# Reordering of the opening phase of the first layer: row normalisation, first value and key/query projections, and the split of weight preparation between the Pool and Vector engines

A Trainium2 kernel in Tile, reviewed for correctness before it was run.

## The reference

~~~python
import jax, jax.numpy as jnp
from jax import lax
import numpy as np
D_MODEL = 1024
BATCH = 1
SEQ = 1024
DEPTH = 2
HEAD_DIM = 64
DSW_GROUPS = ((128, 1), (512, 4), (2048, 16))
DSW_HEADS_PER_GROUP = 4
DSW_HEADS = DSW_HEADS_PER_GROUP * len(DSW_GROUPS)
SB_HEADS = D_MODEL // (4 * HEAD_DIM)
W_A = DSW_HEADS * HEAD_DIM
W_B = SB_HEADS * HEAD_DIM
OUT_A = DSW_HEADS_PER_GROUP * HEAD_DIM
OUT_B = W_B
N_IN = 3 * W_A + 3 * W_B + 2 * D_MODEL
BLOCK = 128
D_FF = 2816
CONV_WIDTH = 3
RMS_EPS = 1e-6
kernel_name = "hybrid_dilated_stickbreaking_gated_block"
def rmsnorm(x, g):
    xf = x.astype(jnp.float32)
    y = xf * lax.rsqrt(jnp.mean(xf * xf, axis=-1, keepdims=True) + RMS_EPS)
    return (y * g.astype(jnp.float32)).astype(x.dtype)
def alibi_slopes(n):
    return jnp.asarray(2.0 ** (-8.0 * np.arange(1, n + 1) / n), dtype=jnp.float32)
def dilated_window_attention(q, k, v, slopes, window, dilation):
    B, S, H, hd = q.shape
    W = window // dilation
    L = S // dilation
    nb = -(-L // W)
    Lp = nb * W
    def to_sub(a):
        a = a.reshape(B, L, dilation, H, hd).transpose(0, 2, 3, 1, 4)
        return jnp.pad(a, ((0, 0), (0, 0), (0, 0), (0, Lp - L), (0, 0)))
    def windows(a):
        ap = jnp.pad(to_sub(a), ((0, 0), (0, 0), (0, 0), (W, 0), (0, 0))).reshape(B, dilation, H, nb + 1, W, hd)
        return jnp.concatenate([ap[:, :, :, :-1], ap[:, :, :, 1:]], axis=-2)
    qs = to_sub(q).reshape(B, dilation, H, nb, W, hd)
    kw = windows(k)
    vw = windows(v).astype(jnp.float32)
    scores = jnp.einsum('brhnqc,brhnkc->brhnqk', qs, kw).astype(jnp.float32) * (hd ** -0.5)
    qi = jnp.arange(W)[:, None]
    kj = jnp.arange(2 * W)[None, :]
    delta = qi + W - kj
    key_sub = (jnp.arange(nb) * W - W)[:, None, None] + kj[None]
    valid = (delta >= 0) & (delta <= W) & (key_sub >= 0)
    bias = -slopes[:, None, None, None] * (delta * dilation).astype(jnp.float32)
    scores = jnp.where(valid, scores + bias, -jnp.inf)
    mx = jnp.max(scores, axis=-1, keepdims=True)
    p = jnp.exp(scores - mx)
    den = jnp.sum(p, axis=-1, keepdims=True)
    o = jnp.einsum('brhnqk,brhnkc->brhnqc', p, vw) / den
    lse = (mx + jnp.log(den))[..., 0]
    o = o.reshape(B, dilation, H, Lp, hd)[:, :, :, :L].transpose(0, 3, 1, 2, 4).reshape(B, S, H, hd)
    lse = lse.reshape(B, dilation, H, Lp)[:, :, :, :L].transpose(0, 3, 1, 2).reshape(B, S, H)
    return o, lse
def dilated_mixture(q, k, v):
    B, S = q.shape[:2]
    slopes = alibi_slopes(DSW_HEADS)
    outs, lses = [], []
    for g, (window, dilation) in enumerate(DSW_GROUPS):
        hs = slice(g * DSW_HEADS_PER_GROUP, (g + 1) * DSW_HEADS_PER_GROUP)
        o, lse = dilated_window_attention(q[:, :, hs], k[:, :, hs], v[:, :, hs], slopes[hs], window, dilation)
        outs.append(o)
        lses.append(lse)
    alpha = jax.nn.softmax(jnp.stack(lses, axis=0), axis=0)
    o = jnp.sum(alpha[..., None] * jnp.stack(outs, axis=0), axis=0)
    return o.reshape(B, S, OUT_A).astype(q.dtype)
def stick_breaking_attention(q, k, v):
    B, S, H, hd = q.shape
    nq = S // BLOCK
    scale = hd ** -0.5
    qb = q.reshape(B, nq, BLOCK, H, hd).transpose(1, 0, 3, 2, 4)
    kt = k.transpose(0, 2, 1, 3)
    vt = v.transpose(0, 2, 1, 3).astype(jnp.float32)
    key_pos = jnp.arange(S)
    def block(args):
        q_blk, i = args
        z = jnp.einsum('bhqc,bhkc->bhqk', q_blk, kt).astype(jnp.float32) * scale
        qpos = i * BLOCK + jnp.arange(BLOCK)
        causal = key_pos[None, :] < qpos[:, None]
        log_stay = jnp.where(causal, jax.nn.log_sigmoid(-z), 0.0)
        later = lax.cumsum(log_stay, axis=3, reverse=True) - log_stay
        attn = jnp.where(causal, jnp.exp(jax.nn.log_sigmoid(z) + later), 0.0)
        return jnp.einsum('bhqk,bhkc->bhqc', attn, vt)
    o = lax.map(block, (qb, jnp.arange(nq)))
    return o.transpose(1, 0, 3, 2, 4).reshape(B, S, H * hd).astype(q.dtype)
def causal_depthwise_conv(a, w, b):
    S = a.shape[1]
    ap = jnp.pad(a, ((0, 0), (CONV_WIDTH - 1, 0), (0, 0)))
    y = b
    for i in range(CONV_WIDTH):
        y = y + ap[:, i:i + S] * w[i]
    return y
def setup_inputs(seed: int = 0) -> dict:
    key = jax.random.key(seed)
    ks = jax.random.split(key, 12)
    f32 = jnp.float32
    x = jax.random.normal(ks[0], (BATCH, SEQ, D_MODEL), f32)
    norm1 = 1.0 + 0.05 * jax.random.normal(ks[1], (DEPTH, D_MODEL), f32)
    w_in = jax.random.normal(ks[2], (DEPTH, D_MODEL, N_IN), f32) * D_MODEL ** -0.5
    b_gate = 0.01 * jax.random.normal(ks[3], (DEPTH, 2 * D_MODEL), f32)
    w_br = jax.random.normal(ks[4], (DEPTH, OUT_A + OUT_B, D_MODEL), f32) * OUT_A ** -0.5
    w_o = jax.random.normal(ks[5], (DEPTH, D_MODEL, D_MODEL), f32) * D_MODEL ** -0.5
    norm2 = 1.0 + 0.05 * jax.random.normal(ks[6], (DEPTH, D_MODEL), f32)
    w_up = jax.random.normal(ks[7], (DEPTH, D_MODEL, 2 * D_FF), f32) * D_MODEL ** -0.5
    conv_w = jax.random.normal(ks[8], (DEPTH, CONV_WIDTH, D_FF), f32) * CONV_WIDTH ** -0.5
    conv_b = 0.01 * jax.random.normal(ks[9], (DEPTH, D_FF), f32)
    w_down = jax.random.normal(ks[10], (DEPTH, D_FF, D_MODEL), f32) * D_FF ** -0.5
    norm_f = 1.0 + 0.05 * jax.random.normal(ks[11], (D_MODEL,), f32)
    return {"x": x, "norm1": norm1, "w_in": w_in, "b_gate": b_gate, "w_br": w_br, "w_o": w_o,
            "norm2": norm2, "w_up": w_up, "conv_w": conv_w, "conv_b": conv_b, "w_down": w_down,
            "norm_f": norm_f}
def reference(x, norm1, w_in, b_gate, w_br, w_o, norm2, w_up, conv_w, conv_b, w_down, norm_f):
    B, S, _ = x.shape
    splits = [W_A, 2 * W_A, 3 * W_A, 3 * W_A + W_B, 3 * W_A + 2 * W_B, 3 * W_A + 3 * W_B]
    for l in range(DEPTH):
        h = rmsnorm(x, norm1[l])
        proj = h @ w_in[l]
        qa, ka, va, qb, kb, vb, gate_pre = jnp.split(proj, splits, axis=-1)
        hd4 = lambda t, n: t.reshape(B, S, n, HEAD_DIM)
        o_a = dilated_mixture(hd4(qa, DSW_HEADS), hd4(ka, DSW_HEADS), hd4(va, DSW_HEADS))
        o_b = stick_breaking_attention(hd4(qb, SB_HEADS), hd4(kb, SB_HEADS), hd4(vb, SB_HEADS))
        gates = jax.nn.sigmoid(gate_pre + b_gate[l])
        g_a, g_b = gates[..., :D_MODEL], gates[..., D_MODEL:]
        merged = g_a * (o_a @ w_br[l, :OUT_A]) + g_b * (o_b @ w_br[l, OUT_A:])
        x = x + merged @ w_o[l]
        h2 = rmsnorm(x, norm2[l])
        up = h2 @ w_up[l]
        a, v = up[..., :D_FF], up[..., D_FF:]
        a = causal_depthwise_conv(a, conv_w[l], conv_b[l])
        x = x + (jax.nn.gelu(a, approximate=False) * v) @ w_down[l]
    return rmsnorm(x, norm_f)
_drawn_inputs = setup_inputs
def setup_inputs(seed=0):
    import zlib
    import numpy as np
    out = dict(_drawn_inputs(seed))
    spreads = {}
    factors = {'b_gate': 25.687, 'conv_b': 7.577}
    for name, (base, spread) in spreads.items():
        noise = np.random.default_rng([zlib.crc32(name.encode()), seed]).standard_normal(out[name].shape)
        drawn = base * np.exp(spread * noise) if base else spread * noise
        out[name] = __import__('jax').numpy.asarray(drawn.astype(out[name].dtype))
    for name, factor in factors.items():
        out[name] = (out[name] * factor).astype(out[name].dtype)
    return out
~~~

## The kernel before

This version passed the check below.

Parts that the change does not touch are left out, as marked.

~~~python
from contextlib import nullcontext
import concourse.bass as bass
import concourse.tile as tile
from concourse import mybir
from concourse._compat import with_exitstack
from concourse.masks import make_identity
F32 = mybir.dt.float32
F32R = mybir.dt.float32r
I32 = mybir.dt.int32
BF16 = mybir.dt.bfloat16
AF = mybir.ActivationFunctionType
ALU = mybir.AluOpType
PSUM = bass.MemoryType.PSUM
DRAM = bass.MemoryType.DRAM
P = 128
T = 1024
D = 1024
KD = D // P
HF = 512
DFF = 2816
NF = DFF // P
W_A = 768
OFF_QA, OFF_KA, OFF_VA = 0, W_A, 2 * W_A
OFF_QB, OFF_KB, OFF_VB = 2304, 2560, 2816
OFF_G = 3072
SCALE = 0.125
FAR = 1e30
SLOPES = [2.0 ** (-8.0 * h / 12) for h in range(1, 13)]
EPS = 1e-6
GRP = 2
NRAW = 2
PT = 6
WARM = 3
GROUPS = (2, 2, 3, 4)
READY = 6
ET = mybir.EngineType
SYNC = mybir.DependencyInfo(mybir.DependencyClass.Sync, mybir.DependencyReason.DATA)
NO_SYNC = mybir.DependencyInfo(mybir.DependencyClass.NoSync, mybir.DependencyReason.DATA)
IN_ORDER = {ET.PE, ET.Activation, ET.DVE, ET.Pool}
HEAD = 4
SECOND = 0.35
LOW = 66
RATE = (1.03, 1.17, 1.27, 1.32)
RATE_N = 0.75
RATE_T = 0.58
EARLY = 5
LEAD = 6
LEAD_N = 7
LEAD_T = 3
AHEAD_B = 3
X_AT = (3, 5, 14, 15)
AHEAD = 200
JOIN = 4
SEND = 4
FAR_JOIN = 6
# ... lines 56 to 58 left out
def trunk_kernel(ctx, tc, x, xt, head0, norm1, vecs, w_in, w_br, w_o, w_up, w_down, norm_f, out, depth=None, probe=None):
# ... lines 60 to 63 left out
    cp = ctx.enter_context(tc.tile_pool(name="cp", bufs=1))
    sb = ctx.enter_context(tc.tile_pool(name="sb", bufs=1))
    ps = ctx.enter_context(tc.tile_pool(name="ps", bufs=2, space=PSUM))
    dr = ctx.enter_context(tc.tile_pool(name="dr", bufs=1, space=DRAM))
    ident = cp.tile([P, P], F32, name="ident")
    make_identity(nc, ident)
    ones = cp.tile([P, 1], F32, name="ones")
    pool.memset(ones, 1.0)
    eps = cp.tile([P, 1], F32, name="eps")
    pool.memset(eps, EPS)
    zero = cp.tile([P, 1], F32, name="zero")
    pool.memset(zero, 0.0)
    over = cp.tile([P, 512], BF16, name="over")
    base0 = cp.tile([P, 256], BF16, name="base0")
    base2 = cp.tile([P, 256], BF16, name="base2")
    LAST = {}
    def masks():
        t = [sb.tile([P, 256], F32, tag="pt", bufs=PT, name=f"msk{i}") for i in range(3)]
# ... lines 82 to 87 left out
        rem = sb.tile([P, 256], I32, tag="pt", bufs=PT, name="rem")
        pool.iota(rem, [[-1, 256]], base=256, channel_multiplier=1)
        one = dve.tensor_scalar(rem, rem, 3, None, ALU.bitwise_and)
        tc.add_manual_dep(one.ins, LAST["g0"], NO_SYNC, reason="in turn")
# ... lines 92 to 94 left out
    vec = cp.tile([P, 120], F32, name="vec")
# ... lines 96 to 98 left out
    g0 = cp.tile([P, KD], F32, name="g0")
    xs = [dr.tile([P, KD, HF], F32, name=f"xs{n}") for n in range(2)]
    gs = dr.tile([KD, 2, P, 2, HF], F32, name="gs")
    gd = dr.tile([NF // 2, 7, P, 2, HF], F32, name="gd")
    obd = dr.tile([P, 2, T], F32, name="obd")
    tk = [dr.tile([2, 64, 4, 2, 4, 256], F32, name=f"tk{i}") for i in range(2)]
    tv = [dr.tile([2, 4, P, 2, 256], F32, name=f"tv{i}") for i in range(2)]
    sk = [dr.tile([2, 2, 64, T], F32, name=f"sk{i}") for i in range(4)]
    sq = [dr.tile([2, 2, 64, T], F32, name=f"sq{i}") for i in range(4)]
    sv = [dr.tile([P, n, KD, P], F32, name=f"sv{n}") for n in (4, 2, 2)]
    dn = [dr.tile([4, T], F32, name=f"dn{i}") for i in range(2)]
    fd = dr.tile([4, T], F32, name="fd")
    def bank(tag, name):
        return ps.tile([P, 512], F32, tag=tag, name=name)
    def small(name, dtype=F32):
        return sb.tile([P, 512], dtype, tag="pt", bufs=PT, name=name)
    def big(name, dtype=F32):
        return sb.tile([P, 2, T], dtype, tag="e8", bufs=6, name=name)
    def quarter(name, dtype=F32, c=HF):
        return sb.tile([P, 2048 // c, c], dtype, tag="xa", bufs=4, name=name)
    def split(hi, lo, src, turn=None, behind=None):
        one = act.copy(hi, src)
        if behind:
            tc.add_manual_dep(one.ins, behind[0], NO_SYNC, reason="behind")
        if turn == "is":
            LAST["act"] = one.ins.name
        elif turn == "waits" and "act" in LAST:
            tc.add_manual_dep(one.ins, LAST["act"], NO_SYNC, reason="in turn")
        LAST["hi"] = one.ins.name
        two = dve.tensor_tensor(lo, src, f32(hi), ALU.subtract)
        if behind:
            tc.add_manual_dep(two.ins, behind[1], NO_SYNC, reason="behind")
# ... lines 131 to 133 left out
    def weights(src, cols, place=None):
# ... lines 135 to 137 left out
        for r in range(0, KD, per):
            raw = sb.tile([P, per, cols], F32, tag="wr", bufs=NRAW, name="w_raw")
# ... lines 140 to 142 left out
            else:
                hi = sb.tile([P, per, cols], F32R, tag="wh", bufs=4, name="w_hi")
                lo = sb.tile([P, per, cols], F32R, tag="wl", bufs=4, name="w_lo")
# ... lines 146 to 367 left out
    H = [[None, None], [None, None]]
    def h_part(n, k):
        return H[n][0][:, k, :], H[n][1][:, k, :]
    def new_h(n):
        H[n] = [
            sb.tile([P, KD, HF], F32R, tag=f"hh{n}", name=f"hh{n}"),
            sb.tile([P, KD, HF], F32R, tag=f"hl{n}", name=f"hl{n}"),
        ]
    X = [None, None]
    def xc(n, e, sub=slice(0, HF)):
        return X[n][e // 4][:, e % 4, sub]
    def x_move(n, out):
# ... lines 380 to 398 left out
    ACC = [None, None]
    def norm_add(n, e, first=False):
        if first:
            ACC[n] = sb.tile([P, HF], F32, tag="ql", bufs=2, name="nrm")
# ... lines 403 to 410 left out
    def table(func, after):
        junk = sb.tile([P, 1], F32, tag="junk", name="junk")
        return act.activation(junk, after, func, bias=eps[:, 0:1], scale=0.0)
    S, B = {}, {}
    def kept_f32(n, e):
        i = e % 4
        if n == 0 or e < 2:
            if e % 2 == 0:
                B[n, e] = sb.tile([P, 2, HF], F32, **(dict(tag="ql", bufs=2) if n else dict(tag="p4", bufs=4)), name="b_f32")
# ... lines 420 to 422 left out
        else:
            B[n, e] = sb.tile([P, HF], F32, tag="bias", name="b_f32")
        return B[n, e]
    RAW = {}
# ... lines 427 to 440 left out
    def norm(n, gain, tag, then=None, keep=False, raw=False):
        acc = ACC[n]
        ss = sb.tile([P, 8], F32, tag="ss", bufs=2, name="ss")
# ... lines 444 to 469 left out
    R = {}
    def new_v(name):
        return [sb.tile([P, 4, 4, P], F32R, tag="ql", bufs=2, name=name) for _ in range(2)]
    def values_part(vt, w, ms):
        for m in ms:
# ... lines 475 to 487 left out
            vv = vt[m // 2][:, :, 2 * (m % 2) : 2 * (m % 2) + 2, :]
            one = act.copy(vv[:, :, :, 0:64], ov)
            two = dve.tensor_tensor(vv[:, :, :, 64:128], ov, f32(vv[:, :, :, 0:64]), ALU.subtract)
            LAST["head"] = one.ins.name, two.ins.name
# ... lines 492 to 495 left out
    def keep_kq(c, n, u, hi, lo):
        there = (sq if c else sk)[u // 2][:, :, :, n * HF : (n + 1) * HF]
        for x, src in enumerate((hi, lo)):
            nc.sync.dma_start(there[x].rearrange("s r t -> (s r) t"), f32(src))
    def in_parts(c, scale, hi, lo, x):
        if c:
            one = act.mul(hi, x, scale)
            two = dve.scalar_tensor_tensor(lo, x, scale, f32(hi), ALU.mult, ALU.subtract)
        else:
            one = act.copy(hi, x)
            two = dve.tensor_tensor(lo, x, f32(hi), ALU.subtract)
        return one.ins, two.ins
# ... lines 508 to 542 left out
    def fold(dst, o):
        n = o.shape[-1]
        tmp = small("fold")
        with tc.high_priority(offset=AHEAD):
            act.copy(tmp[0:64, :n], o[64:128, :])
            dve.tensor_tensor(dst, o[0:64, :], tmp[0:64, :n], ALU.add)
    SCANS = []
    def fetch_row(j):
        u, qp = j // 4, 3 - j % 4
        if j == 0:
            R["kv"] = sb.tile([P, 2, T], F32R, tag="xa", bufs=4, name="kv")
            R["slots"] = sb.tile([P, 4, 2, 256], F32R, tag="xa", bufs=4, name="slots")
            one = pool.memset(f32(R["slots"][64:128, :, 1, :]), 0.0)
            tc.add_manual_dep(one.ins, LAST["again"], NO_SYNC, reason="behind")
        t = slice(256 * qp, 256 * qp + 256)
        k, q = (y[u // 2][:, u % 2, :, t] for y in (sk, sq))
        for x in range(2):
# ... lines 560 to 562 left out
    def fetch_values(j):
        u, qp = j // 4, 3 - j % 4
        t = slice(256 * qp, 256 * qp + 256)
        nc.sync.dma_start(f32(R["kv"][:, 1, t]).rearrange("p (b c) -> p b c", c=P), sv[0][:, u, 2 * qp : 2 * qp + 2, :])
    def fetch_whole(v):
        kv = R["kvn", v] = sb.tile([P, 2, T], F32R, tag="xa", bufs=4, name="kv")
# ... lines 569 to 574 left out
    def stick_item(dense, u, qp):
        q, k, v = R["slots"][:, qp], R["kv"][:, 0, :], R["kv"][:, 1, :]
        pr, s = divmod(u, 2)
        rows, st, shared, left = {}, {}, {}, []
        def score(a):
            L = P * (2 * qp + a + 1)
            bt = rows[a] = sb.tile([P, T], F32, tag="p4", bufs=4, name="beta")
            if a == 0:
                st[0] = sb.tile([P, 2, T], F32, tag="xa", bufs=4, name="stay")
            sv = st[0][:, a, :]
            for c1 in range(L, 0, -512):
# ... lines 586 to 589 left out
                with tc.high_priority(offset=AHEAD):
                    act.activation(bt[:, c0:c1], z[:, :w], AF.Sigmoid)
                    last = act.activation(sv[:, c0:c1], z[:, :w], AF.Sigmoid, scale=-1.0)
                    if (u, qp, a, c0) == (3, 0, 1, 0):
                        one = table(AF.Exp, zero[:, 0:1])
                        tc.add_manual_dep(one.ins, last.ins.name, NO_SYNC, reason="behind")
                    if c1 == L:
                        pool.affine_select(bt[:, L - P : L], bt[:, L - P : L], [[-1, P]], ALU.is_gt, 0.0, base=0, channel_multiplier=1)
                (SCANS if c1 == L else left).append((shared, bt, sv, c0, c1, L))
            if a:
# ... lines 600 to 602 left out
        def scans(most):
            while SCANS and most:
# ... lines 605 to 611 left out
                if "dve" in LAST:
                    tc.add_manual_dep(one.ins, LAST["dve"], NO_SYNC, reason="in turn")
# ... lines 614 to 625 left out
        def apply(kb):
# ... lines 627 to 631 left out
            values_on(
                o,
                [(v[:, (kb + j) * P : (kb + j + 1) * P], slice(P if first and j else 0, 256), slice(256 * j, 256 * j + (P if first and j else 256))) for j in range(2)],
                shared[kb],
                first,
# ... lines 637 to 644 left out
    def near_item(dense, pr, s):
        if s == 0:
            R["st0", pr] = sb.tile([P, 2, 2, 8], F32, tag="st0", bufs=2, name="st0")
        if "on" not in R:
            R["on"] = sb.tile([P, 2, T], F32, tag="xa", bufs=4, name="on")
# ... lines 650 to 653 left out
        def score(m):
            if m == 0:
                shared["bias"] = sb.tile([P, 512], F32, tag="bias", name="bias0")
                dve.tensor_scalar(shared["bias"][:, 0:256], base0, SLOPES[slot], None, ALU.mult)
            if m % 2 == 0:
                got[m // 2] = sb.tile([P, T], F32, tag="p4", bufs=4, name="p0")
# ... lines 660 to 667 left out
            for b, c, zz in todo:
                pp = got[b // 4][:, 256 * (b % 4) + c : 256 * (b % 4) + 256]
                nm = st[:, 0, s, b : b + 1]
                dve.tensor_tensor_reduce(pp, zz, shared["bias"][:, c:256], 1.0, 3e38, ALU.add, ALU.min, nm)
                act.activation(pp, pp, AF.Exp, bias=nm, scale=-1.0, accum_out=st[:, 1, s, b : b + 1])
            if m == 3:
                dense.near = slot + 1
# ... lines 675 to 683 left out
        def apply(i, some, n, first, last):
# ... lines 685 to 688 left out
            for kb, bs in some:
                c0, nb = (bs[0] - 4 * n) * P, len(bs) * P
                todo.append((v[:, kb * P : (kb + 1) * P], slice(c0, c0 + nb), slice(w * P, w * P + nb)))
                w += len(bs)
            values_on(o, todo, shared[i], first, last)
            if last:
                fold(on[64 * s : 64 * s + 64, pr, n * HF : (n + 1) * HF], o)
                if s == 1 and n == 1:
                    tp = bank("o", "st0_t")
                    pe.transpose(tp[0:32, 0:P], st.rearrange("p a s b -> p (a s b)"), ident)
                    row = sb.tile([32, P], F32, tag="pt", bufs=PT, name="st0_r")
                    with tc.high_priority(offset=AHEAD):
                        act.copy(row, tp[0:32, 0:P])
                    nc.sync.dma_start(dn[pr].rearrange("c (b p) -> (c b) p", p=P), row)
        micro = []
# ... lines 704 to 719 left out
    def fetch_kq(i):
        if i < 2:
            t = R["kq", i] = sb.tile([P, 2, 3, 256], F32R, tag="xa", bufs=4, name="t_kq")
            pool.memset(f32(t[64:128, :, 2, :]), 0.0)
        t, there = R["kq", i % 2], tk[i // 8][i // 4 % 2, :, i % 4]
        with tc.high_priority(offset=AHEAD):
# ... lines 726 to 731 left out
    def far_item(dense, pr, s, r, share):
        i = 8 * pr + 4 * s + r
        slot = 2 * pr + s
        if s == 0 and r == 0:
            R["st1", pr] = sb.tile([P, 2, 2, 2, 4], F32, tag="st1", bufs=2, name="st1")
# ... lines 737 to 739 left out
        def score():
            if r == 0:
                bias = share["bias"] = sb.tile([P, 2, 256], F32, tag="bias", name="bias1")
# ... lines 743 to 745 left out
            pt = shared["p"] = sb.tile([P, T], F32, tag="p4", bufs=4, name="p1")
# ... lines 747 to 755 left out
            for n in range(2):
# ... lines 757 to 762 left out
                with tc.high_priority(offset=AHEAD):
                    LAST["red"] = dve.tensor_tensor_reduce(pp, zz, bb, 1.0, 3e38, ALU.add, ALU.min, nm).ins.name
                    act.activation(flat, flat, AF.Exp, bias=nm, scale=-1.0, accum_out=st[:, 1, s, n, r : r + 1])
            if (s, r) == (1, 3):
                factors(dense, pr)
# ... lines 768 to 774 left out
        def apply(g):
            if r % 2 == 0 and g == 0:
                share["o"] = bank("o", "o1")
            o, oc, vt = share["o"], 256 * (r % 2), R["v", i][:, g]
            todo = [(vt[:, 0:P], slice(oc, oc + 256), slice(0, 256)), (vt[:, P:256], slice(oc + P, oc + 256), slice(256, 384))]
            values_on(o, todo, shared[g], r % 2 == 0 and g == 0, r % 2 == 1 and g == 1)
            if g == 1:
                dense.applied = i + 1
            if r % 2 == 1 and g == 1:
                if R["ot", pr] is None:
                    R["ot", pr] = sb.tile([P, T], F32, tag="ot", name="ot")
# ... lines 786 to 789 left out
    def near_stats(pr):
        sn = R["sn", pr] = sb.tile([P, 2, 2, 2, 4], F32, tag="sn", bufs=1, name="sn")
        nc.sync.dma_start(sn.rearrange("j a s n r -> j (a s) n r"), tok_view(dn[pr]))
    def factors(dense, pr):
        sn, st = R["sn", pr], R["st1", pr]
        nat, far_ = (t.rearrange("j a s n r -> j a (s n r)") for t in (sn, st))
        w = sb.tile([P, 6, 16], F32, tag="sw", bufs=1, name="sw")
        f = R["f", pr] = sb.tile([P, 2, 2, 2, 4], F32, tag="sf", bufs=1, name="sf")
# ... lines 798 to 814 left out
        if pr == 0:
            R["fx", pr] = [sb.tile([P, T], F32, tag="p4", bufs=4, name="fx") for _ in range(2)]
        def send():
            tp = bank("t", "f_t")
            pe.transpose(tp[0:32, 0:P], fr, ident)
            row = sb.tile([32, P], F32, tag="pt", bufs=PT, name="f_r")
            with tc.high_priority(offset=AHEAD):
                act.copy(row, tp[0:32, 0:P])
            nc.gpsimd.dma_start(fd.rearrange("c (k p) -> (c k) p", p=P), row)
            for a in range(2):
# ... lines 825 to 830 left out
        for a in range(2):
            fx = sb.tile([P, 2, 4, 2, 64], F32, tag="p4", bufs=4, name="fx")
            for s in range(2):
                act.copy(fx[:, :, :, s, :], f[:, a, s, :, :].unsqueeze(3).to_broadcast([P, 2, 4, 64]))
            R["fx", pr].append(fx.rearrange("p n r s c -> p n r (s c)"))
    def join(dense, pr):
        on, ot = R["on"], R["ot", pr]
        def sent(step):
            first, second = R["fx", pr]
            for n in range(2):
                half = slice(n * HF, (n + 1) * HF)
                far = second.rearrange("p (r n j) -> p n r j", r=4, n=2)[:, n]
                mine = on[:, pr, half].rearrange("p (j r) -> p r j", r=4)
# ... lines 844 to 849 left out
                tc.add_manual_dep(one.ins, LAST["dve"], NO_SYNC, reason="in turn")
# ... lines 851 to 872 left out
    def yields(one):
        for k in ("red", "dve"):
            if k in LAST:
                tc.add_manual_dep(one.ins, LAST[k], NO_SYNC, reason="in turn")
    def piece(src, turn=None, behind=None):
        hi = sb.tile([P, 512], F32R, tag="wh", bufs=4, name="w_hi")
        lo = sb.tile([P, 512], F32R, tag="wl", bufs=4, name="w_lo")
        yields(split(hi, lo, src, turn, behind))
        return hi, lo
    def seven(o, w, b, first, last):
        for i, (rh, rl) in enumerate(b):
            c = slice(i * P, (i + 1) * P)
            pe.matmul(o, w[0][:, c], rh, start=(first and i == 0), stop=False, skip_group_check=True)
            pe.matmul(o, w[0][:, c], rl, start=False, stop=False, skip_group_check=True)
# ... lines 887 to 889 left out
    def block_sums(dense, l):
        b12, b22, b11, b21 = (lambda i, n=n, k=k: RAW[n, k][:, i, :] for n in range(2) for k in range(2))
        room = {}
        def free(t, i):
            if i % 2 == 0:
                x = sb.tile([P, 2, HF], F32, tag="p4", bufs=4, name="h_sum")
                room[t, i], room[t, i + 1] = x[:, 0, :], x[:, 1, :]
            return room[t, i]
        def behind(one, eng=1):
            tc.add_manual_dep(one.ins, LAST["head"][eng], NO_SYNC, reason="behind")
        def sum1(i):
            one = dve.tensor_tensor(free(1, i), b12(i), b11(i), ALU.subtract)
            behind(one)
            tc.add_manual_dep(one.ins, LAST["h"], NO_SYNC, reason="behind")
# ... lines 904 to 968 left out
    def pair(dense, l, offs, tiled, put):
# ... lines 970 to 973 left out
        raw = sb.tile([P, 4, 512], F32, tag="ql", bufs=2, name="in_a")
        for c in range(2):
# ... lines 976 to 979 left out
            tc.add_manual_dep(one.ins, LAST["sv"], NO_SYNC, reason="behind")
        a11, a12, a21, a22 = (raw[:, i, :] for i in range(4))
        yield
        def after(one):
            tc.add_manual_dep(one.ins, LAST["pair"], NO_SYNC, reason="behind")
# ... lines 985 to 994 left out
        for dst, src in ((a21, a22), (a11, a12)):
            one = after(dve.tensor_tensor(dst, src, a11, ALU.subtract))
            if "mult" in LAST:
                tc.add_manual_dep(one.ins, LAST["mult"], NO_SYNC, reason="behind")
# ... lines 999 to 1001 left out
        u = sb.tile([P, T], F32, tag="wr", bufs=NRAW, name="u")
# ... lines 1003 to 1007 left out
        with tc.high_priority(offset=AHEAD):
            act.copy(view(u1), grid(pa))
        w7 = piece(a21, "waits")
        yield from seven(pc, w5, S[1], True, True)
        yield
        with tc.high_priority(offset=AHEAD):
            act.copy(view(u5), grid(pc))
        w2 = piece(a12)
        yield from seven(pa, w6, S[2], False, True)
        with tc.high_priority(offset=AHEAD):
            act.copy(view(u2), grid(pa))
        w4 = piece(a22)
        dense.last(0)
# ... lines 1021 to 1046 left out
        with tc.high_priority(offset=AHEAD):
            act.copy(view(last), grid(pa))
        put(1, 1, last)
        yield
    def pair_kq(dense, l, g, pr):
# ... lines 1052 to 1057 left out
        def store(c, n, x, room):
# ... lines 1059 to 1061 left out
            if (c, n) == (1, 1) and "act" in LAST:
                for one, there in zip(names, (LAST["act"], LAST["dve"])):
                    tc.add_manual_dep(one, there, NO_SYNC, reason="in turn")
# ... lines 1065 to 1080 left out
    def pair_v(dense, l, g):
        def turn(c, n, f):
# ... lines 1083 to 1086 left out
            vv = sb.tile([P, 2, 4, P], F32R, tag="ot", name="vv")
            wv = vv.rearrange("p h r c -> p r h c")
            with tc.high_priority(offset=AHEAD):
                act.copy(wv[:, :, :, 0:64], tw)
                dve.tensor_tensor(wv[:, :, :, 64:128], tw, f32(wv[:, :, :, 0:64]), ALU.subtract)
            if g:
# ... lines 1093 to 1114 left out
    def mixer(l, pending):
# ... lines 1116 to 1156 left out
        def branches():
            ob = sb.tile([P, 2, T], F32, tag="xa", bufs=4, name="ob_in")
            nc.sync.dma_start(ob, obd)
            R["ob"] = ob
        def in_two(nm, halves=range(2)):
# ... lines 1162 to 1165 left out
            for n in halves:
                for c in range(2):
                    sl = slice(n * HF, (n + 1) * HF)
                    one = split(hi[:, c, sl], lo[:, c, sl], src[:, c, sl])
                    if nm == "b" and n:
# ... lines 1171 to 1174 left out
        def gate_load(i):
            if i < len(todo):
                n, e = todo[i]
                gt = gts[i] = sb.tile([P, 2, HF], F32, tag="p4", bufs=4, name="gin")
                nc.sync.dma_start(gt, gs[e, n])
        def gate_on(i):
            if i < len(todo):
                n, e = todo[i]
                for ab in range(2):
                    one = act.activation(gts[i][:, ab, :], gts[i][:, ab, :], AF.Sigmoid, bias=bg[:, 0, ab * KD + e : ab * KD + e + 1])
                    if i == 0:
                        tc.add_manual_dep(one.ins, LAST["act"], NO_SYNC, reason="behind")
# ... lines 1187 to 1189 left out
        def branch_in(i):
            if i < len(todo):
                e, wb = todo[i][1], big("br_w", F32R)
                raw = sb.tile([P, 4, 256], F32, tag="wr", bufs=NRAW, name="br_raw")
# ... lines 1194 to 1198 left out
        def merged(n, e, m):
            act.copy(H[n][0][:, e, :], m)
            pool.tensor_tensor(H[n][1][:, e, :], m, f32(H[n][0][:, e, :]), ALU.subtract)
        wo = [wo_chunk(l, n, e) for n in range(2) for e in range(KD)]
        for i in range(3):
# ... lines 1204 to 1214 left out
        for i, ab in order:
            n, e = todo[i]
            sl = slice(n * HF, (n + 1) * HF)
            if i not in seen:
                if e == 0:
# ... lines 1220 to 1225 left out
            gt = gts[i]
            ec = slice((e % 2) * P, (e % 2 + 1) * P)
            o = bank("s" if ab and i < 2 else (("ps", "s"), ("t", "o"))[ab][i // 2 % 2], "br_ps")
            (wh, wl), (xh, xl) = wb[ab], oh["ab"[ab]]
# ... lines 1230 to 1254 left out
    def ffn(l, pending, final):
# ... lines 1256 to 1258 left out
        def new_c(j):
# ... lines 1260 to 1262 left out
            c = sb.tile([P, 2, HF], F32, **(dict(tag="p4", bufs=4) if j % 2 else dict(tag="ot")), name="cv")
# ... lines 1264 to 1267 left out
        def conv(j, u):
            tap, bias = taps(j)
            c = new_c(j)
            act.activation(c, u, AF.Identity, bias=bias, scale=tap[2])
            yield
            dve.scalar_tensor_tensor(c[:, 1:], u[:, 0 : T - 1], tap[1], c[:, 1:], ALU.mult, ALU.add)
# ... lines 1274 to 1277 left out
        def conv_half(j, n, o, halo):
# ... lines 1279 to 1281 left out
            c = C[j][n]
            act.activation(c, o, AF.Identity, bias=bias, scale=tap[2])
            dve.scalar_tensor_tensor(c[:, 1:], o[:, 0 : HF - 1], tap[1], c[:, 1:], ALU.mult, ALU.add)
            dve.scalar_tensor_tensor(c[:, 2:], o[:, 0 : HF - 2], tap[0], c[:, 2:], ALU.mult, ALU.add)
# ... lines 1286 to 1315 left out
        def spill(j, i, src):
            g = sb.tile([P, 2, HF], F32R, tag="p4", bufs=4, name="g")
# ... lines 1318 to 1349 left out
        def up_plain(j, order, turns, extra):
# ... lines 1351 to 1355 left out
            halo = sb.tile([P, 2], F32, tag="halo", bufs=2, name="halo")
# ... lines 1357 to 1382 left out
        def up(j):
            def src(vv):
                return w_up[l][:, vv * DFF + j * P : vv * DFF + (j + 1) * P].rearrange("(k p) n -> p k n", p=P)
            raw = sb.tile([P, 4, 512], F32, tag="ql", bufs=2, name="up_a")
# ... lines 1387 to 1403 left out
            u = sb.tile([P, T], F32, tag="wr", bufs=NRAW, name="u")
# ... lines 1405 to 1407 left out
            yield from seven(pa, w1, half(1, 0), True, True)
            act.copy(u1, pa)
            w7 = piece(a21)
            yield
            yield from seven(pc, w5, S[1], True, True)
            act.copy(u5, pc)
            w2 = piece(a12)
            yield
            yield from seven(pa, w6, S[2], False, True)
            act.copy(u2, pa)
            w4 = piece(a22)
            yield "turn"
# ... lines 1420 to 1450 left out
        def down(box):
# ... lines 1452 to 1457 left out
            def load_raw(g, i, tag):
                q = at[g] + i
                t = sb.tile([P, 2, T], F32, tag="ql", bufs=2, name="wd_raw") if tag == "ql" else big("wd_raw")
                nc.sync.dma_start(t, w_down[l][2 * q * P : (2 * q + 2) * P, :].rearrange("(j p) n -> p j n", p=P))
                raws[g, i] = [t[:, 0, 0:512], t[:, 1, 0:512], t[:, 0, 512:1024], t[:, 1, 512:1024]]
            def load_g():
# ... lines 1464 to 1468 left out
                else:
                    t = sb.tile([P, GROUPS[g], 2, HF], F32R, tag=("hh0", "hl0", "hh1", "hl1")[s % 4], name="gd_in")
# ... lines 1471 to 1479 left out
            def prep_one(s, v, i):
# ... lines 1481 to 1496 left out
                if tag == "p4":
                    w = sb.tile([P, 2, HF], F32R, tag="p4", bufs=4, name="wd")
# ... lines 1499 to 1515 left out
            def product_of(s, e, also=False):
                g, k = flat[s]
                o = banks[k][e]
                c = slice(e * P, (e + 1) * P)
                m = GROUPS[g]
                for i in range(m):
# ... lines 1522 to 1615 left out
    def leave(rest, last):
        ss = sb.tile([P, 8], F32, tag="ss", bufs=2, name="ss")
        fs = sb.tile([P, 8], F32, tag="ss", bufs=2, name="fs")
        add = sb.tile([P, 6, 16], F32, tag="sw", bufs=1, name="add")[:, 0, :]
        ys = [sb.tile([P, 4, D], F32, tag=tag, name="y") for tag in ("hh0", "hl0")]
# ... lines 1621 to 1627 left out
        def first_half():
            act.activation(ss[:, 0:4], totals(0), AF.Sqrt, bias=eps[:, 0:1], scale=1.0 / D)
            dve.reciprocal(fs[:, 0:4], ss[:, 0:4])
            yield
# ... lines 1632 to 1641 left out
        def across(c):
            rb = bank("o", "nrm_b")
            pe.transpose(rb[:, 0:P], fs[:, 4 + c : 5 + c].to_broadcast([P, P]), ident)
            y = ys[1][:, c, HF:D].rearrange("p (e t) -> p e t", e=4)
            scale = rb[:, 0:P].rearrange("p (a t) -> p a t", a=1).to_broadcast([P, 4, P])
            dve.tensor_tensor(y, X[1][1][:, :, c * P : (c + 1) * P], scale, ALU.mult)
            nc.sync.dma_start(out[2][:, c], y)
        def features():
# ... lines 1650 to 1653 left out
        def tokens(c):
            t = slice(c * P, (c + 1) * P)
            o = bank(("ps", "s")[c % 2], "f_ps")
            for d in range(4):
# ... lines 1658 to 1669 left out
            act.activation(small("sq"), o, AF.Square, accum_out=add[:, 4 + c : 5 + c])
            act.activation(ss[:, 4 + c : 5 + c], add[:, 4 + c : 5 + c], AF.Sqrt, bias=add[:, c : c + 1], scale=1.0 / D)
            f = fs[:, 4 + c : 5 + c]
            dve.reciprocal(f, ss[:, 4 + c : 5 + c])
# ... lines 1674 to 1678 left out
            for h in range(2 if c == 3 else 1):
                part_ = slice(h * 256, (h + 1) * 256) if c == 3 else slice(0, HF)
                dve.scalar_tensor_tensor(y[:, part_], o[:, part_], f, gain[:, part_], ALU.mult, ALU.mult)
                nc.sync.dma_start(there[:, part_], y[:, part_])
# ... lines 1683 to 1692 left out
    def first(dense):
        g_raw = sb.tile([KD, P], F32, tag="ot", name="g_raw")
        nc.scalar.dma_start(g_raw, norm1[0].rearrange("(c p) -> c p", p=P))
        gb = [bank("o", "gb") for _ in range(2)]
        ss = [sb.tile([P, 8], F32, tag="ss", bufs=2, name="ss") for _ in range(2)]
# ... lines 1698 to 1701 left out
        def load(i):
            xr.append(sb.tile([P, T], F32, tag="p4", bufs=4, name="xr"))
            nc.sync.dma_start(xr[i], xin[i * P : (i + 1) * P, :])
        def weights_in(r):
            there = head0[:, 0 : 256 * KD].rearrange("p (k n) -> p k n", n=256)
            nc.sync.dma_start(raw[:, r : r + 2, :], there[:, r : r + 2, :])
        load(0)
        weights_in(0)
        weights_in(2)
        load(1)
        weights_in(4)
        weights_in(6)
        load(2)
        load(3)
        wp = bank("t", "warm")
        def fill(n):
            for _ in range(n):
                pe.matmul(wp[:, 0:P], ident, ident, start=True, stop=True)
        def turned(src, tag):
# ... lines 1721 to 1723 left out
            return [tp.rearrange("p (e t) -> p e t", e=4) for tp in got]
        def square(i):
            act.activation(scaled[:, i, :] if i < 2 else xr[i], xr[i], AF.Square, accum_out=ss[i // 4][:, i % 4 : i % 4 + 1])
        def roots(a, b):
            s = ss[a // 4][:, a % 4 : b % 4 or 4]
            act.activation(s, s, AF.Sqrt, bias=eps[:, 0:1], scale=1.0 / D)
        def factors(a, b):
            n = b - a
# ... lines 1732 to 1734 left out
        def scale_rows(i):
            for h in range(2):
                hd = slice(h * HF, (h + 1) * HF)
                dve.scalar_tensor_tensor(scaled[:, i, hd], xr[i][:, hd], factor(i), gb[h], ALU.mult, ALU.mult)
        wv, w_parts = [], {}
        def weights_hi(r, copy=act.copy):
            hi = sb.tile([P, 2, 256], F32R, tag="wh", bufs=4, name="w_hi")
            lo = sb.tile([P, 2, 256], F32R, tag="wl", bufs=4, name="w_lo")
            copy(hi, raw[:, r : r + 2, :])
            wv.extend((hi[:, i, :], lo[:, i, :]) for i in range(2))
            w_parts[r] = hi, lo
        def weights_lo(r, eng=dve):
            hi, lo = w_parts[r]
            eng.tensor_tensor(lo, raw[:, r : r + 2, :], f32(hi), ALU.subtract)
        def place(i, h):
            return (y[:, 4 * h : 4 * h + 4, i * P : (i + 1) * P] for y in H[0])
        def rows_hi(i, tp, h):
            act.copy(next(place(i, h)), tp[h])
        def rows_lo(i, tp, h):
            hi, lo = place(i, h)
            dve.tensor_tensor(lo, tp[h], f32(hi), ALU.subtract)
        def values(todo, ks, begin=False, end=False):
            for k in ks:
                for i, (o, t) in enumerate(todo):
# ... lines 1759 to 1764 left out
                    pe.matmul(to, hl, wv[k][0], start=False, stop=(end and k == KD - 1 and t % 2 == 1), skip_group_check=True)
        def values_out(m, o, low):
            ov = o.rearrange("p (j h c) -> p h j c", j=2, h=4)
            vv = vt[m // 2][:, :, 2 * (m % 2) : 2 * (m % 2) + 2, :]
            if low:
                one = dve.tensor_tensor(vv[:, :, :, 64:128], ov, f32(vv[:, :, :, 0:64]), ALU.subtract)
                LAST["head"] = LAST["pair"], one.ins.name
            else:
                LAST["pair"] = act.copy(vv[:, :, :, 0:64], ov).ins.name
        def keep_v(h):
            LAST["sv"] = nc.sync.dma_start(sv[0][:, :, 4 * h : 4 * h + 4, :], f32(vt[h])).ins.name
# ... lines 1776 to 1786 left out
        raw_h(0)
        square(0)
        roots(0, 1)
        factors(0, 1)
        weights_hi(0)
# ... lines 1792 to 1794 left out
        tp0 = turned(scaled[:, 0, :], "s")
        fill(1)
        weights_lo(0)
        new_h(0)
        rows_hi(0, tp0, 0)
        rows_lo(0, tp0, 0)
        rows_hi(0, tp0, 1)
        weights_lo(2)
        square(1)
        rows_lo(0, tp0, 1)
        roots(1, 2)
        weights_hi(4, pool.tensor_copy)
        weights_lo(4, pool)
        weights_hi(6, pool.tensor_copy)
        weights_lo(6, pool)
        factors(1, 2)
        scale_rows(1)
        vt = new_v("vb")
        o1, o2 = bank("ps", "v_ps"), bank("ps", "v_ps")
        late = quarter("x_late").rearrange("p a (b c) -> p (a b) c", c=2 * P)
        for h in range(2):
            nc.sync.dma_start(late[:, 4 * h : 4 * h + 4, :], x_first(0, 2 * P, HF)[:, 4 * h : 4 * h + 4, :])
        kq_raw = quarter("kq_raw")
        nc.sync.dma_start(kq_raw.rearrange("p a b -> p (a b)"), head0[:, 256 * KD :])
        for i in range(4, 8):
            load(i)
        raw_h(1)
        for q in range(4):
            nc.sync.dma_start(RAW[1, q // 2][:, 2 * (q % 2) : 2 * (q % 2) + 2, :], x_first(1, HF, T)[:, 2 * q : 2 * q + 2, :])
        values([(o1, 0)], range(4), True)
        tp1 = turned(scaled[:, 1, :], "t")
        square(2)
        square(3)
        roots(2, 4)
        factors(2, 4)
        rb = across(2, 2)
        values([(o1, 0)], range(4, 8))
        late_t = slice(2 * P, HF)
        def scale(n, k):
            src = RAW[1, k // 4][:, k % 4, :] if n else late[:, k, :]
            dst = src if n else RAW[0, k // 4][:, k % 4, late_t]
            dve.scalar_tensor_tensor(dst, src, g0[:, k : k + 1], rb1 if n else rb, ALU.mult, ALU.mult)
        def late_two(q, low):
            k = slice(2 * q, 2 * q + 2)
            src = RAW[0, q // 2][:, 2 * (q % 2) : 2 * (q % 2) + 2, late_t]
            hi, lo = (y[:, k, late_t] for y in H[0])
            if low:
                dve.tensor_tensor(lo, src, f32(hi), ALU.subtract)
            else:
                act.copy(hi, src)
        rows_hi(1, tp1, 0)
        rows_hi(1, tp1, 1)
        scale(0, 0)
        rows_lo(1, tp1, 0)
        rows_lo(1, tp1, 1)
        scale(0, 1)
        values([(o1, 1)], range(KD), False, True)
        kq_w = [place_w(1, "kq_w") for _ in range(2)]
        def kq_two(c, r):
            src = kq_raw[:, 2 * c + r // 4, :].rearrange("p (k n) -> p k n", n=P)
            hi, lo = (y.rearrange("p (k n) -> p k n", n=P)[:, r : r + 4, :] for y in kq_w[c])
            pool.tensor_copy(hi, src)
            pool.tensor_tensor(lo, src, f32(hi), ALU.subtract)
        for q in range(4):
            late_two(q, False)
            if q < 3:
                scale(0, 2 * q + 2)
            late_two(q, True)
            if q < 3:
                scale(0, 2 * q + 3)
            c, r = divmod(4 * q, 8)
            kq_two(c, r)
            values([(o2, 2), (o2, 3)], (2 * q, 2 * q + 1), True, True)
        square(4)
        values_out(0, o1, False)
        values_out(0, o1, True)
        square(5)
        square(6)
        square(7)
        roots(4, 8)
        values_out(1, o2, False)
        values_out(1, o2, True)
        keep_v(0)
        t = slice(0, 2 * P)
        for k in range(2):
            hi, lo = (f32(y[:, 4 * k : 4 * k + 4, t]) for y in H[0])
            LAST["again"] = dve.tensor_tensor(RAW[0, k][:, :, t], hi, lo, ALU.add).ins.name
        factors(4, 8)
        new_h(1)
        table(AF.Sigmoid, ss[1][:, 0:1])
# ... lines 1885 to 1893 left out
            LAST["head"] = [x.name for x in in_parts(c, SCALE, hi, lo, o[c])]
            LAST["pair"] = LAST["head"][0]
            keep_kq(c, 0, 0, hi, lo)
        for k in range(6):
            kq_step(0, k)
        rb1 = across(4, 4)
        for k in range(6, KD):
            kq_step(0, k)
        for k in range(KD):
            kq_step(1, k)
        for k in range(KD):
            scale(1, k)
            hi, lo = H[1][0][:, k, :], H[1][1][:, k, :]
            act.copy(hi, RAW[1, k // 4][:, k % 4, :])
            LAST["h"] = dve.tensor_tensor(lo, RAW[1, k // 4][:, k % 4, :], f32(hi), ALU.subtract).ins.name
            if k == 3:
                kq_out(0)
        kq_out(1)
        dense.prime(1)
        yield
        ov = [bank("t", "v_ps") for _ in range(2)]
        for k in range(KD):
            values([(ov[t // 2 - 2], t) for t in range(4, 8)], [k], True, True)
            yield
        for m in (2, 3):
# ... lines 1919 to 1930 left out
_INS = ["x", "xt", "head0", "norm1", "vecs", "w_in", "w_br", "w_o", "w_up", "w_down", "norm_f"]
# ... lines 1932 to 1949 left out
_OUTS = [(P, KD, HF), (HF, HF), (P, 3, 4, P), (P, HF)]
# ... lines 1951 to 1958 left out
def kernel(**inputs):
# ... lines 1960 to 1965 left out
    for name in _INS:
        a = np.ascontiguousarray(inputs[name])
        arrays[f"in_{name}_dram"] = a
        args.append(nc.dram_tensor(f"in_{name}_dram", a.shape, mybir.dt.from_np(a.dtype), kind="ExternalInput").ap())
    args.append([nc.dram_tensor(f"out_{i}_dram", a, F32, kind="ExternalOutput").ap() for i, a in enumerate(_OUTS)])
# ... lines 1971 to 1975 left out
~~~

## The change

The change shortens the opening of the kernel by ordering each engine's work closer to when its inputs arrive. Token rows 4 and 5 are loaded sooner, the squares are spread through the value projection, and the second row tile is split into high and low parts earlier so that TensorE can continue with its products. The low parts of the first key/query weights move from Pool to VectorE and are spread between the evacuations. The rebuilding of `RAW[0]` from its parts is put off until after the second half of `h` is made, and the scaling of that half runs one chunk ahead of its split.

~~~diff
--- before.py
+++ after.py
@@ -1794,16 +1794,16 @@
         fill(4)
         tp0 = turned(scaled[:, 0, :], "s")
         fill(1)
         weights_lo(0)
+        weights_lo(2)
         new_h(0)
+        square(1)
+        roots(1, 2)
         rows_hi(0, tp0, 0)
         rows_lo(0, tp0, 0)
         rows_hi(0, tp0, 1)
-        weights_lo(2)
-        square(1)
         rows_lo(0, tp0, 1)
-        roots(1, 2)
         weights_hi(4, pool.tensor_copy)
         weights_lo(4, pool)
         weights_hi(6, pool.tensor_copy)
         weights_lo(6, pool)
@@ -1813,23 +1813,31 @@
         o1, o2 = bank("ps", "v_ps"), bank("ps", "v_ps")
         late = quarter("x_late").rearrange("p a (b c) -> p (a b) c", c=2 * P)
         for h in range(2):
             nc.sync.dma_start(late[:, 4 * h : 4 * h + 4, :], x_first(0, 2 * P, HF)[:, 4 * h : 4 * h + 4, :])
+        load(4)
+        load(5)
         kq_raw = quarter("kq_raw")
         nc.sync.dma_start(kq_raw.rearrange("p a b -> p (a b)"), head0[:, 256 * KD :])
-        for i in range(4, 8):
-            load(i)
+        load(6)
+        load(7)
         raw_h(1)
         for q in range(4):
             nc.sync.dma_start(RAW[1, q // 2][:, 2 * (q % 2) : 2 * (q % 2) + 2, :], x_first(1, HF, T)[:, 2 * q : 2 * q + 2, :])
         values([(o1, 0)], range(4), True)
         tp1 = turned(scaled[:, 1, :], "t")
         square(2)
+        values([(o1, 0)], range(4, 8))
+        rows_hi(1, tp1, 0)
+        rows_lo(1, tp1, 0)
+        rows_hi(1, tp1, 1)
+        rows_lo(1, tp1, 1)
         square(3)
         roots(2, 4)
         factors(2, 4)
+        values([(o1, 1)], range(4))
         rb = across(2, 2)
-        values([(o1, 0)], range(4, 8))
+        values([(o1, 1)], range(4, 8), False, True)
         late_t = slice(2 * P, HF)
         def scale(n, k):
             src = RAW[1, k // 4][:, k % 4, :] if n else late[:, k, :]
             dst = src if n else RAW[0, k // 4][:, k % 4, late_t]
@@ -1841,45 +1849,39 @@
             if low:
                 dve.tensor_tensor(lo, src, f32(hi), ALU.subtract)
             else:
                 act.copy(hi, src)
-        rows_hi(1, tp1, 0)
-        rows_hi(1, tp1, 1)
         scale(0, 0)
-        rows_lo(1, tp1, 0)
-        rows_lo(1, tp1, 1)
         scale(0, 1)
-        values([(o1, 1)], range(KD), False, True)
         kq_w = [place_w(1, "kq_w") for _ in range(2)]
-        def kq_two(c, r):
+        def kq_two(c, r, low):
             src = kq_raw[:, 2 * c + r // 4, :].rearrange("p (k n) -> p k n", n=P)
             hi, lo = (y.rearrange("p (k n) -> p k n", n=P)[:, r : r + 4, :] for y in kq_w[c])
-            pool.tensor_copy(hi, src)
-            pool.tensor_tensor(lo, src, f32(hi), ALU.subtract)
+            if low:
+                dve.tensor_tensor(lo, src, f32(hi), ALU.subtract)
+            else:
+                pool.tensor_copy(hi, src)
         for q in range(4):
             late_two(q, False)
             if q < 3:
                 scale(0, 2 * q + 2)
+                scale(0, 2 * q + 3)
             late_two(q, True)
-            if q < 3:
-                scale(0, 2 * q + 3)
-            c, r = divmod(4 * q, 8)
-            kq_two(c, r)
+            kq_two(*divmod(4 * q, 8), False)
+            if q in (1, 2):
+                square(3 + q)
             values([(o2, 2), (o2, 3)], (2 * q, 2 * q + 1), True, True)
-        square(4)
+        kq_two(0, 0, True)
+        square(6)
         values_out(0, o1, False)
         values_out(0, o1, True)
-        square(5)
-        square(6)
         square(7)
         roots(4, 8)
         values_out(1, o2, False)
+        kq_two(0, 4, True)
+        kq_two(1, 0, True)
         values_out(1, o2, True)
         keep_v(0)
-        t = slice(0, 2 * P)
-        for k in range(2):
-            hi, lo = (f32(y[:, 4 * k : 4 * k + 4, t]) for y in H[0])
-            LAST["again"] = dve.tensor_tensor(RAW[0, k][:, :, t], hi, lo, ALU.add).ins.name
         factors(4, 8)
         new_h(1)
         table(AF.Sigmoid, ss[1][:, 0:1])
         wkq = [[tuple(y.rearrange("p (k n) -> p k n", n=P)[:, k, :] for y in kq_w[c]) for k in range(KD)] for c in range(2)]
@@ -1893,23 +1895,31 @@
             hi, lo = small("kq_h", F32R), small("kq_l", F32R)
             LAST["head"] = [x.name for x in in_parts(c, SCALE, hi, lo, o[c])]
             LAST["pair"] = LAST["head"][0]
             keep_kq(c, 0, 0, hi, lo)
-        for k in range(6):
+        for k in range(4):
             kq_step(0, k)
         rb1 = across(4, 4)
-        for k in range(6, KD):
+        for k in range(4, KD):
             kq_step(0, k)
         for k in range(KD):
             kq_step(1, k)
+        scale(1, 0)
+        kq_two(1, 4, True)
         for k in range(KD):
-            scale(1, k)
+            src = RAW[1, k // 4][:, k % 4, :]
             hi, lo = H[1][0][:, k, :], H[1][1][:, k, :]
-            act.copy(hi, RAW[1, k // 4][:, k % 4, :])
-            LAST["h"] = dve.tensor_tensor(lo, RAW[1, k // 4][:, k % 4, :], f32(hi), ALU.subtract).ins.name
+            act.copy(hi, src)
+            if k < KD - 1:
+                scale(1, k + 1)
+            LAST["h"] = dve.tensor_tensor(lo, src, f32(hi), ALU.subtract).ins.name
             if k == 3:
                 kq_out(0)
         kq_out(1)
+        t = slice(0, 2 * P)
+        for k in range(2):
+            hi, lo = (f32(y[:, 4 * k : 4 * k + 4, t]) for y in H[0])
+            LAST["again"] = dve.tensor_tensor(RAW[0, k][:, :, t], hi, lo, ALU.add).ins.name
         dense.prime(1)
         yield
         ov = [bank("t", "v_ps") for _ in range(2)]
         for k in range(KD):
~~~

## The check

The check is the build for the chip, then a run in the instruction-level simulator with its race detector on. The run must end, and the outputs must be finite and agree with the reference within bounds. The ways it can end:

A. it passes
B. a data race: two accesses to the same memory (SBUF, PSUM or DRAM) that nothing orders, a PSUM bank conflict among them
C. a semaphore race: a wait that different increments can meet, or an increment or clear that is not ordered with a wait and can change what the wait sees
D. deadlock or hang: instructions wait on each other for ever, whether the build finds the cycle, the simulator stops, or the run times out
E. NaN or inf turns up in an output or on the way
F. wrong values: finite, but they differ from the reference by more than the check allows
G. a read of memory that was never written or still holds another tile's data, or an access out of bounds
H. the build refuses the kernel: no space, an operand or instruction that the hardware rules do not allow, or a check of the builder such as low-precision accumulation
I. the chip stops the program with an error

## The review, before the run

**Key/query weights (least trusted).** Each `kq_w[c]` holds high and low parts for eight k chunks. `kq_two(c, r, low)` writes four chunks, `r` to `r + 3`.

- Before, one call wrote both parts: `pool.tensor_copy(hi, src)` and then `pool.tensor_tensor(lo, ...)`. All four calls stood ahead of the projection.
- Now the loop `kq_two(*divmod(4 * q, 8), False)` writes only high parts, for (0,0), (0,4), (1,0) and (1,4).
- Low parts come from four separate calls. `kq_two(0, 0, True)`, `kq_two(0, 4, True)` and `kq_two(1, 0, True)` stand before the `kq_step` loops.
- `kq_two(1, 4, True)` stands after `for k in range(KD): kq_step(1, k)`.

`wkq[c][k]` is a (high, low) pair. The body of `kq_step` is not shown, but the visible `values` includes a low-activation product, and both weight parts are packed into `wkq`. A split fp32 product needs high×high, high×low and low×high. So `kq_step(1, 4)` to `kq_step(1, 7)` should read columns 512 to 1023 of the low part of `kq_w[1]`. No earlier instruction in the code writes those columns.

Tile takes dependencies from code order. It therefore records the later DVE subtraction as a write after a read and makes it wait for those four steps. It cannot order the write before the read. The scheduler does not repair this, and no race appears because the pair is ordered, only in the wrong direction.

The consequence depends on the slot. If it is fresh, the bytes are NaN, they enter the accumulator of `o[1]`, and `kq_out(1)` carries them into the queries. If the slot held an earlier tile, the simulator refuses the read. The only escape is a `kq_out` that performs the low products itself. The earlier placement of the other three low calls argues against that.

**PSUM group of `o1`.** The call for t = 1 is cut into `range(4)` and `range(4, 8), False, True`. Only the first t = 0 call begins the group, and only k = 7 with t = 1 stops it. The flags are unchanged. `rows_hi(1, ...)` and `rows_lo(1, ...)` now precede both halves. Safe.

**Banks for `tp1`, `rb`, `rb1`.** `tp1` is drained earlier than before. `across(2, 2)` still follows `factors(2, 4)`, and `across(4, 4)` still follows `factors(4, 8)`. Safe.

**Token rows, tag `p4`, four slots.** `load(4)` and `load(5)` reuse the slots of rows 0 and 1, which are done after `scale_rows(1)`. `load(6)` and `load(7)` wait for `square(2)` and `square(3)`. Those squares need nothing queued behind these loads, so there is no cycle. All eight squares are still issued, with 4 to 7 before `roots(4, 8)`.

**`late` and `RAW[0]`.** `scale(0, 0)` and `scale(0, 1)` precede the loop. Trip q scales 2q+2 and 2q+3 before trip q+1 splits them. Safe.

**Second half of `h`.** `scale(1, 0)` precedes the loop, and trip k scales k+1 before trip k+1 reads it. The last trip skips the call. Each low part reads an already scaled `src`. Safe.

**`LAST["again"]` and `t`.** The two additions now follow `kq_out(1)` but still precede `dense.prime(1)` and the yield. `H[0]` is not rewritten in between. The later users of `RAW[0]` and of `LAST["again"]` come after them. Safe as far as shown.

**Weights at the head.** `weights_lo(2)` moves ahead of `new_h(0)` and needs only `weights_hi(2)`. `square(1)` and `roots(1, 2)` precede `factors(1, 2)`. Safe.

**Dtypes and engines.** The DVE subtraction into an F32R low part has the same form as `weights_lo`. No numerical rule changes.

Chances: A 6%, B 2%, C 1%, D 3%, E 35%, F 3%, G 47%, H 3%, I 0%.

Forecast: G

## The result

The version read memory that it had not written, or went out of bounds.

~~~text
RuntimeError: Attempt to read data for sbuf tensor kq_w_309 (id: 51) accessed memory that's uninitialized
~~~

## The repair

A later version passed the same check. Against the failing version:

~~~diff
--- before.py
+++ after.py
@@ -1873,58 +1873,61 @@
         kq_two(0, 0, True)
         square(6)
         values_out(0, o1, False)
         values_out(0, o1, True)
         square(7)
         roots(4, 8)
         values_out(1, o2, False)
         kq_two(0, 4, True)
         kq_two(1, 0, True)
-        values_out(1, o2, True)
-        keep_v(0)
+        def again(k):
+            t = slice(0, 2 * P)
+            hi, lo = (f32(y[:, 4 * k : 4 * k + 4, t]) for y in H[0])
+            LAST["again"] = dve.tensor_tensor(RAW[0, k][:, :, t], hi, lo, ALU.add).ins.name
+        again(0)
         factors(4, 8)
         new_h(1)
         table(AF.Sigmoid, ss[1][:, 0:1])
         wkq = [[tuple(y.rearrange("p (k n) -> p k n", n=P)[:, k, :] for y in kq_w[c]) for k in range(KD)] for c in range(2)]
         o = [bank("s", "kq_ps"[c:]) for c in range(2)]
         def kq_step(c, k):
             (lh, ll), (rh, rl) = wkq[c][k], h_part(0, k)
             pe.matmul(o[c], lh, rh, start=(k == 0), stop=False)
             pe.matmul(o[c], lh, rl, start=False, stop=False)
             pe.matmul(o[c], ll, rh, start=False, stop=(k == KD - 1))
         def kq_out(c):
             hi, lo = small("kq_h", F32R), small("kq_l", F32R)
             LAST["head"] = [x.name for x in in_parts(c, SCALE, hi, lo, o[c])]
             LAST["pair"] = LAST["head"][0]
             keep_kq(c, 0, 0, hi, lo)
         for k in range(4):
             kq_step(0, k)
         rb1 = across(4, 4)
+        scale(1, 0)
+        kq_two(1, 4, True)
         for k in range(4, KD):
             kq_step(0, k)
         for k in range(KD):
             kq_step(1, k)
-        scale(1, 0)
-        kq_two(1, 4, True)
         for k in range(KD):
             src = RAW[1, k // 4][:, k % 4, :]
             hi, lo = H[1][0][:, k, :], H[1][1][:, k, :]
             act.copy(hi, src)
             if k < KD - 1:
                 scale(1, k + 1)
             LAST["h"] = dve.tensor_tensor(lo, src, f32(hi), ALU.subtract).ins.name
+            if k == 0:
+                values_out(1, o2, True)
+                keep_v(0)
             if k == 3:
                 kq_out(0)
         kq_out(1)
-        t = slice(0, 2 * P)
-        for k in range(2):
-            hi, lo = (f32(y[:, 4 * k : 4 * k + 4, t]) for y in H[0])
-            LAST["again"] = dve.tensor_tensor(RAW[0, k][:, :, t], hi, lo, ALU.add).ins.name
+        again(1)
         dense.prime(1)
         yield
         ov = [bank("t", "v_ps") for _ in range(2)]
         for k in range(KD):
             values([(ov[t // 2 - 2], t) for t in range(4, 8)], [k], True, True)
             yield
         for m in (2, 3):
             values_out(m, ov[m - 2], False)
             values_out(m, ov[m - 2], True)
~~~

## Which parts matter

Each of these was run through the same check:

- only the part of the repair at lines 1902 to 1902 (from `for k in range(4, KD):`) of the failing version: passed the check
- only the part of the repair at lines 1906 to 1907 (from `scale(1, 0)`) of the failing version: read memory that it had not written, or went out of bounds, as before
- only the part of the repair at lines 1915 to 1915 (from `if k == 3:`) of the failing version: read memory that it had not written, or went out of bounds, as before

## Why

**The fault.** The change splits the preparation of the first key/query weights into high parts on Pool and low parts on DVE. The four high calls stay in the loop over `q`. The low calls are spread out, and the last one lands too late:

`for k in range(KD): kq_step(1, k)`, then `scale(1, 0)`, then `kq_two(1, 4, True)`.

Each `kq_two(c, r, low)` covers chunks `r` to `r + 3`. Before the `kq_step` loops, the low parts written are:
- (0,0) and (0,4), which make all of `kq_w[0]`;
- (1,0), which makes chunks 0 to 3 of `kq_w[1]`.

The repair's context lines print `kq_step`. Its third product is `pe.matmul(o[c], ll, rh, start=False, stop=(k == KD - 1))`, where `ll` is the low part of chunk `k`.

The eight steps for c = 0 find their low parts written, and so do `kq_step(1, 0)` to `kq_step(1, 3)`. `kq_step(1, 4)` is the first to read a low chunk that no earlier line writes. Only `kq_two(1, 4, True)` writes chunks 4 to 7, and it follows all these steps in the code.

Tile derives order from code order, so it can only make that write wait for the reads. The simulator meets an unwritten read and reports `kq_w_309 (id: 51) accessed memory that's uninitialized`. The number does not say which weight tile this is, because `place_w` is left out. The count over the calls points to the low part of `kq_w[1]`.

**The repair.** The part that matters inserts `scale(1, 0)` and `kq_two(1, 4, True)` ahead of `for k in range(4, KD):`, after `rb1 = across(4, 4)`. Run alone, it passes. The low chunks 4 to 7 are then written before any step for c = 1, so Tile makes TensorE wait for DVE. This cures the fault, because the steps now read the right data. `kq_two(1, 4, True)` is the line that does it. `scale(1, 0)` touches `RAW[1, 0]`, not the weights.

Deleting the old pair at lines 1906 to 1907 alone fails as before, since the low chunks are then never written. The lines put in before `if k == 3:` also fail alone. The `again` function and the removal of the earlier `values_out(1, o2, True)` and `keep_v(0)` have no run of their own, but the passing part does without them.

The deletion still matters for the numbers. If the passing partial run kept the old pair, as its line range suggests, `scale(1, 0)` ran twice. For n = 1 it is in place (`dst = src if n else ...`), so one chunk of the second half was multiplied twice by `g0` and `rb1`. The gain is drawn as 1 plus 0.05 times a normal. If `rb1` holds the reciprocal root mean square, as its use suggests, it is near 1 for standard normal rows. The double scaling would then be small, and the bounds could let it pass. The repeated `kq_two` would only rewrite the same values. A repair that moves only `kq_two(1, 4, True)` and leaves `scale(1, 0)` in place should suffice; not run.

**Not settled.** Whether the partial run held the pair twice, and how large an error the bounds allow, are not shown.

## On a chip

It would do harm: nothing makes the four last steps for c = 1 wait for their low weights, so TensorE would multiply whatever bytes lay in that part of SBUF and add the products to the first queries. This rests on the code and on how Tile orders instructions; no chip run is shown, and what those bytes would hold is not known.

## The review in hindsight

The review found the cause. The step that decided it was listing the four low calls against the `kq_step` loops and seeing that the one for (1,4) "stands after" the loop for c = 1. It also saw that Tile can order the write only behind the read.

Its account of the outcome had one weak point. It wrote of the slot "If it is fresh, the bytes are NaN, they enter the accumulator of `o[1]`", and kept the refusal for a slot that "held an earlier tile". The tool refused the read as `uninitialized`. The letter was right. If the slot was fresh, the refusal came on the condition that the review had tied to NaN spreading, to which it gave 35% as E.

It left open an escape through `kq_out`, whose opening line was left out. The repair's context closes it: `kq_out` splits and stores `o[c]`, scaled for c = 1, and issues no matmul; the low product is in `kq_step`.

## What to carry to other kernels

When one helper that wrote two buffers is split into separately placed calls, list every call's range for each buffer and set it against the first reader of that range in code order. Tile orders by code order, so a write placed after its reader is held behind it, and neither the scheduler nor the race detector puts that right. When moving a statement that works in place, such as a scaling, make sure that the old copy goes: a partial repair that passes the check may still apply it twice.
